# A change to a kernel

A Trainium2 kernel in raw Bass. Each change is traced through the code before it is run; then its result is given, and at the end why.

## The inputs

From the reference program:

~~~python
D_MODEL = 1024
BATCH = 1
SEQ = 512
DEPTH = 2
CHUNK = 64
GDN_HEADS = 8
GDN_DK = 128
GDN_DV = 128
GDN_CONV = 4
GDN_QK = GDN_HEADS * GDN_DK
GDN_V = GDN_HEADS * GDN_DV
GDN_IN = 2 * GDN_QK + 2 * GDN_V + 2 * GDN_HEADS
GDN_DT_MIN = 1e-3
GDN_DT_MAX = 1e-1
S5_GROUP = 16
S5_GROUPS = D_MODEL // S5_GROUP
S5_STATE = 64
S5_DT_MIN = 1e-3
S5_DT_MAX = 1e-1
D_FF = 11 * D_MODEL // 4
N_EXPERTS = 8
TOP_K = 2
D_FF_EXPERT = D_FF // 2
N_EVEN = (DEPTH + 1) // 2
N_ODD = DEPTH // 2
ALPHA = (2 * DEPTH) ** 0.25
BETA_INIT = (8 * DEPTH) ** -0.25
LN_EPS = 1e-5
NORM_EPS = 1e-6
HEAD_DIM = 64
A_HEADS = 6
A_NOPE = 64
A_ROPE = 32
A_V = 64
Q_LORA = 768
KV_LORA = 256
ROPE_THETA = 10000.0
B_HEADS = 6
DILATED_PATTERNS = ((128, 1), (512, 4), (2048, 16))
C_HEADS = 4
IDX_HEADS = 8
IDX_DIM = 64
TOPK_MAX = 256
Q_BLOCK = 128
A_WIDTH = A_HEADS * A_V
B_WIDTH = B_HEADS * HEAD_DIM
C_WIDTH = C_HEADS * HEAD_DIM
MIX_WIDTH = A_WIDTH + B_WIDTH + C_WIDTH
N_ALIBI = B_HEADS + C_HEADS
def setup_inputs(seed=0):
    out = dict(first_inputs(seed))
    for name, value in second_inputs(seed + 1).items():
        if name != "x":
            out[name + "_2"] = value
    return out
def setup_inputs(seed=0):
    import zlib
    import numpy as np
    out = dict(_drawn_inputs(seed))
    spreads = {}
    factors = {'gdn_norm_g': 6.693,
     's5_lam_re': 8.0,
     's5_lam_im': 3.652,
     's5_log_dt': 3.563,
     's5_b_re': 4.418,
     's5_b_im': 4.339,
     's5_c_re': 4.316,
     's5_c_im': 4.614,
     'moe_b_router': 8.0,
     'b_ada_2': 6.07,
     'q_norm_g_2': 8.0,
     'kv_norm_g_2': 8.0,
     'w_uk_2': 2.756}
    for name, (base, spread) in spreads.items():
        noise = np.random.default_rng([zlib.crc32(name.encode()), seed]).standard_normal(out[name].shape)
        drawn = base * np.exp(spread * noise) if base else spread * noise
        out[name] = jnp.asarray(drawn.astype(out[name].dtype))
    for name, factor in factors.items():
        out[name] = (out[name] * factor).astype(out[name].dtype)
    return out
~~~

## The kernel

This version passes the check below. Parts that the changes do not touch are left out, as marked.

~~~python
from contextlib import ExitStack
import numpy as np
import concourse.bass as bass
from concourse import mybir
F32 = mybir.dt.float32
F32R = mybir.dt.float32r
ALU = mybir.AluOpType
ACT = mybir.ActivationFunctionType
AX_X = mybir.AxisListType.X
P = 128
D = 1024
KD = D // P
# ... lines 13 to 27 left out
EXPERTS = 8
ALL = slice(None)
RING = 4
RING_COLS = 2080
UP_COLS = 256
class Weights:
    def __init__(self, ring, ring_r, loaded, used):
        self.ring, self.ring_r, self.loaded, self.used = ring, ring_r, loaded, used
        self.tiles, self.first, self.size, self.holds = [], {}, {}, {}
# ... lines 37 to 40 left out
    def plan(self, stage, sources):
        self.first[stage], self.size[stage] = len(self.tiles), len(sources)
# ... lines 43 to 46 left out
    def view(self, index, lo=False):
        src, slot, _ = self.tiles[index]
        k, n = src.shape[1], src.shape[2]
        return (self.ring_r if lo else self.ring)[:, slot, 0:k * n].rearrange("p (k n) -> p k n", n=n)
    def flat(self, stage, i):
        src, slot, _ = self.tiles[self.first[stage] + i]
        return [r[:, slot, 0:src.shape[1] * src.shape[2]] for r in (self.ring, self.ring_r)]
    def arrived(self, eng, stage, i):
        _, slot, ready = self.tiles[self.first[stage] + i]
        eng.wait_ge(self.loaded[slot], ready)
    def take(self, pe, stage, i):
        self.arrived(pe, stage, i)
        return self.view(self.first[stage] + i)
    def leave(self, matmul, stage, i):
        matmul.then_inc(self.used, 1)
        self.n_released += 1
        self.released[self.first[stage] + i] = self.n_released
# ... lines 64 to 66 left out
    def fill(self, sp, stage):
# ... lines 68 to 80 left out
        if stage in self.first:
            self.passed = self.first[stage] + self.size[stage]
# ... lines 83 to 92 left out
        self.loads, self.after = None, None
# ... lines 94 to 132 left out
class SplitTiles:
# ... lines 134 to 144 left out
    def split_hi(self, act, j):
# ... lines 146 to 150 left out
        if j >= 2:
            act.wait_ge(W.used, W.released[W.first[self.name] + j - 2])
# ... lines 153 to 166 left out
    def take(self, pe, j):
        lo = self.W.view(self.W.first[self.name] + j, True)
# ... lines 169 to 172 left out
def three_pass(nc, out, left, right, first, last, leave=None):
    (lh, ll), (rh, rl) = left, right
    m = nc.tensor.matmul(out, lh, rh, start=first, stop=False)
# ... lines 176 to 615 left out
def gdn_conv(prog, name, dests, taps, hi, conv, sq, sums):
# ... lines 617 to 619 left out
    with ExitStack() as own:
        padded = prog.sbuf(name + "_padded", [P, 2, PAD + S], own)
        with Stage(prog, name) as st:
            product, copied = st.counter("product"), st.counter("copied")
            convolved, activated = st.counter("convolved"), st.counter("activated")
            zeroed, dve_link = st.counter("zeroed"), st.counter("dve_link")
# ... lines 626 to 628 left out
            def _(pool):
                nc.gpsimd.memset(padded[:, :, 0:PAD], 0.0).then_inc(zeroed, 1)
# ... lines 631 to 675 left out
            def _(dve):
                link = linker(dve, dve_link)
                dve.wait_ge(zeroed, 1)
# ... lines 679 to 863 left out
def gdn_inverse(prog, name, h0, beta, am, pair, inv_t, prod):
# ... lines 865 to 875 left out
    with Stage(prog, name) as st:
# ... lines 877 to 879 left out
        corner_ready, placed = st.counter("corner_ready"), st.counter("placed")
# ... lines 881 to 958 left out
        def _(act):
# ... lines 960 to 962 left out
            for i in range(HG):
                act.wait_ge(updated, N - HG + i + 1)
                for rows in (low, high):
                    nc.scalar.activation(full(i, rows)[:, :, rows], blocks(pair[rows, i, W:2 * W]), ACT.Copy).then_inc(placed, 1)
            for i in range(HG):
                act.wait_ge(corner_ready, i + 1)
                nc.scalar.activation(full(i, low)[:, :, high], blocks(ps[low, HG + i, 0:W]), ACT.Copy, scale=-1.0
                                     ).then_inc(placed, 1)
# ... lines 971 to 1161 left out
GROUPS, GC, GP = 64, 16, 64
PAIRS = GROUPS // 2
STEP = P // GC
NJ = S // STEP
# ... lines 1166 to 1170 left out
GSTEP = 8
# ... lines 1172 to 1179 left out
class S5Constants:
    def __init__(self, prog, own):
        self.par = prog.sbuf("s5_par", [P, KD + 3 * PAIRS + STEP + 1], own)
# ... lines 1183 to 1185 left out
        self.bbar = prog.sbuf("s5_bbar", [P, 2, PAIRS, GC], own)
        self.pw = prog.sbuf("s5_pow", [P, 2, STEP + 1, PAIRS], own)
        self.a8 = prog.sbuf("s5_a8", [P, 2, 2, PAIRS], own)
class Parameters:
    QUADS = 4
    FIRST_SPLIT, PER_SPLIT = 9, 2
    BLOCKS = 3 * D // P
    def __init__(self, prog, st, inp, s5):
# ... lines 1194 to 1200 left out
        self.c, self.b, self.tmp = (room[:, i * D:(i + 1) * D].rearrange("p (r q c) -> p r q c", r=2, c=GC) for i in range(3))
        n = self.QUADS * (STEP + 1) * GC
        self.q, self.q_tmp = (room[:, D + a * n:D + b * n].rearrange("p (r q i c) -> p r q i c", q=self.QUADS, c=GC, i=STEP + 1)
                              for a, b in ((0, 2), (2, 3)))
        self.row = room[:, 3 * D:4 * D]
        spare = prog.weights.ring[:, RAW, :]
        self.w = spare[:, 0:12 * PAIRS].rearrange("p (a q) -> p a q", q=PAIRS)
        self.ang = spare[:, 12 * PAIRS:(12 + 3 * (STEP + 1)) * PAIRS].rearrange("p (a i q) -> p a i q", a=3, q=PAIRS)
# ... lines 1209 to 1223 left out
    def blocks_at(self, split):
        first = (split - self.FIRST_SPLIT) * self.PER_SPLIT
        return range(max(first, 0), min(max(first + self.PER_SPLIT, 0), DEPTH * self.BLOCKS))
# ... lines 1227 to 1272 left out
    def angles(self, dve):
# ... lines 1274 to 1279 left out
        rep = [P, STEP + 1, PAIRS]
# ... lines 1281 to 1291 left out
    def poles(self, dve):
# ... lines 1293 to 1322 left out
        rep = [P, PAIRS, GC]
# ... lines 1324 to 1330 left out
        for r in range(2):
            nc.vector.tensor_copy(a8[:, 0, r, :], pow_re[:, STEP, :])
        ts(a8[:, 1, 0, :], pow_im[:, STEP, :], -1.0, None, ALU.mult)
        link(nc.vector.tensor_copy(a8[:, 1, 1, :], pow_im[:, STEP, :]))
        dve.sem_inc(self.poles_done, 1)
    def output_powers(self, dve, n):
# ... lines 1337 to 1339 left out
        shape = [P, self.QUADS, STEP + 1, GC]
# ... lines 1341 to 1371 left out
def load_turned(prog, sp, u_blk, f):
    groups = P // GC
    src = prog.u_dram[f].rearrange("(g c) (i j) -> i c g j", c=GC, j=NJ)
    for i in range(STEP):
        sp.dma_start(u_blk[i * GC:(i + 1) * GC, f * groups:(f + 1) * groups, :], src[i]).then_inc(prog.u_landed, 16)
def s5_project(prog, name, u_feat, u_blk, pow_re, pow_im, bbar, p_t):
# ... lines 1378 to 1380 left out
    with ExitStack() as own:
        tmp = prog.sbuf(name + "_tmp", [P, 2, PAIRS, GC], own)
        with Stage(prog, name) as st:
# ... lines 1384 to 1397 left out
            def _(act):
                def copy_out(f):
                    act.wait_ge(proj.product, f + 1)
                    nc.scalar.activation(u_feat[:, f].rearrange("p i j -> p j i"),
                                         proj.out(f).rearrange("p (j i) -> p j i", i=STEP), ACT.Copy).then_inc(proj.act_copied, 1)
# ... lines 1403 to 1425 left out
def s5_tables(prog, name, p_t, into, u_blk, e_all):
    nc, ps, ident = prog.nc, prog.ps, prog.ident
    jobs = [(r, q0) for r in range(2) for q0 in range(0, PAIRS, 4)]
    with Stage(prog, name) as st:
# ... lines 1430 to 1436 left out
        def _(pe):
# ... lines 1438 to 1443 left out
            pe.wait_ge(prog.u_landed, 16 * STEP * KD)
            for n in range(8):
# ... lines 1446 to 1448 left out
                for q in range(8 * b, 8 * b + 8):
                    for gp in range(2):
                        m = nc.tensor.matmul(ps[gp * GP:(gp + 1) * GP, n, (q % 8) * NJ:(q % 8 + 1) * NJ],
                                             into[:, r, q, gp * GP:(gp + 1) * GP], u_blk[:, PAIRS * gp + q, :],
# ... lines 1453 to 1467 left out
                nc.scalar.activation(*e_out(n), ACT.Copy)
        @st.vector
        def _(dve):
            for i in range(1, len(jobs), 2):
                dve.wait_ge(turned, i + 1)
                nc.vector.tensor_copy(*turned_out(i)).then_inc(dve_copied, 1)
            for n in range(1, 8, 2):
                dve.wait_ge(product, n + 1)
                nc.vector.tensor_copy(*e_out(n))
BACK = [(t, STEP - 1 - t) for t in range(STEP)]
def real_powers(prog, dve, link, x, pow_re, pow_im, out, taus, tmp):
    nc = prog.nc
    for tau, at in taus:
        re, im = (p[:, tau, :].unsqueeze(2).to_broadcast([P, PAIRS, GC]) for p in (pow_re, pow_im))
        nc.vector.tensor_tensor(tmp[:, 0], x[:, 0], re, ALU.mult)
        link(nc.vector.tensor_tensor(tmp[:, 1], x[:, 1], im, ALU.mult))
        link(nc.vector.tensor_tensor(out[:, at], tmp[:, 0], tmp[:, 1], ALU.subtract))
def imaginary_powers(prog, eng, tmp, link, x, pow_re, pow_im, out, taus):
    for tau, at in taus:
        re, im = (p[:, tau, :].unsqueeze(2).to_broadcast([P, PAIRS, GC]) for p in (pow_re, pow_im))
        eng.tensor_tensor(tmp[:, 0], x[:, 0], im, ALU.mult)
        link(eng.tensor_tensor(tmp[:, 1], x[:, 1], re, ALU.mult))
        link(eng.tensor_tensor(out[:, at], tmp[:, 0], tmp[:, 1], ALU.add))
def s5_layer(prog, inp, s5):
    nc, ps, W = prog.nc, prog.ps, prog.weights
    with ExitStack() as own:
        def new(name, shape, c=own):
            return prog.sbuf(name, shape, c)
        u_feat = new("s5_ufeat", [P, KD, STEP, NJ])
        with ExitStack() as core:
            pw, bbar = s5.pw, s5.bbar
            u_blk = new("s5_ublk", [P, GROUPS, NJ], core)[:, :, :]
            he = new("s5_he", [P, 2, NJ * 2 * PAIRS], core)
            h_all = he[:, 0, :].rearrange("p (j r q) -> p j r q", r=2, q=PAIRS)
            e_all = he[:, 1, :].rearrange("p (j r q) -> p j r q", r=2, q=PAIRS)
            p_t = he[:, :, :].rearrange("p r (q i c) -> p r q i c", q=PAIRS, c=GC)
            layer_norm(prog, "ffn_ln", inp["ln_gb"][1])
            s5_project(prog, "s5_u", u_feat, u_blk, pw[:, 0], pw[:, 1], bbar, p_t)
            with ExitStack() as phase:
                into = new("s5_into", [P, 2, PAIRS, P], phase)
                s5_tables(prog, "s5_tables", p_t, into, u_blk, e_all)
            with ExitStack() as phase:
                q_re, q_im = (new(f"s5_q{r}", [P, PAIRS, STEP + 1, GC], phase) for r in range(2))
                room = prog.x_free.rearrange("p k n -> p (k n)")
                n_steps, n_powers = 3 * BLOCKS * 2 * PAIRS, 2 * BLOCK * 2 * PAIRS
                steps = room[:, 0:n_steps].rearrange("p (a b n) -> p a b n", a=3, n=2 * PAIRS)
                powers = room[:, n_steps:n_steps + n_powers].rearrange("p (a b n) -> p a b n", a=2, n=2 * PAIRS)
                spare = room[:, n_steps + n_powers:n_steps + n_powers + 2 * BLOCK * 2 * PAIRS].rearrange(
                    "p (a b n) -> p a b n", a=2, n=2 * PAIRS)
                s5_scan(prog, h_all, e_all, s5.a8, steps, powers, spare, bbar, q_re, q_im, u_blk)
                s5_outputs(prog, "s5_outputs", q_re, q_im, h_all)
        s5_gelu(prog, u_feat, s5.d_skip)
BLOCKS = 8
BLOCK = NJ // BLOCKS
def block_powers(prog, pool, link, a8, x, tmp, out_re, out_im):
    nc = prog.nc
    tt = nc.gpsimd.tensor_tensor
    def part(n, r):
        return x[:, n - 1, r * PAIRS:(r + 1) * PAIRS]
    def parts(n0, n1, r):
        return x[:, n0 - 1:n1 - 1, r * PAIRS:(r + 1) * PAIRS]
    nc.gpsimd.tensor_copy(part(1, 0), a8[:, 0, 0, :])
    link(nc.gpsimd.tensor_copy(part(1, 1), a8[:, 1, 1, :]))
    n = 1
    while n < BLOCK:
        shape = [P, n, PAIRS]
        re, im = parts(1, n + 1, 0), parts(1, n + 1, 1)
        top_re, top_im = (part(n, r).unsqueeze(1).to_broadcast(shape) for r in range(2))
        t = [tmp[:, i * (BLOCK // 2):i * (BLOCK // 2) + n, j * PAIRS:(j + 1) * PAIRS] for i in range(2) for j in range(2)]
        tt(t[0], re, top_re, ALU.mult)
        tt(t[1], im, top_im, ALU.mult)
        tt(t[2], re, top_im, ALU.mult)
        link(tt(t[3], im, top_re, ALU.mult))
        tt(parts(n + 1, 2 * n + 1, 0), t[0], t[1], ALU.subtract)
        link(tt(parts(n + 1, 2 * n + 1, 1), t[2], t[3], ALU.add))
        n *= 2
    for r in range(2):
        nc.gpsimd.tensor_copy(out_re[:, :, r * PAIRS:(r + 1) * PAIRS], x[:, :, 0:PAIRS])
    nc.gpsimd.tensor_scalar(out_im[:, :, 0:PAIRS], x[:, :, PAIRS:], -1.0, None, ALU.mult)
    return nc.gpsimd.tensor_copy(out_im[:, :, PAIRS:], x[:, :, PAIRS:])
# ... lines 1548 to 1561 stand in the diff
        return x.rearrange("p (g b) n -> p b g n", b=2)[:, gp]
    with Stage(prog, name) as st:
        link_sem, pool_link = st.counter("dve_link"), st.counter("pool_link")
        q_landed = [st.counter(f"q_landed_{s}") for s in range(NS)]
        powers_ready = st.counter("powers_ready")
        zeroed, lag_ready, lag_copied = st.counter("zeroed"), st.counter("lag_ready"), st.counter("lag_copied")
# ... lines 1568 to 1573 stand in the diff
                pe.wait_ge(q_landed[s], 32)
                if s >= 2:
                    pe.wait_ge(lag_copied, s - 1)
                for g in range(GSTEP):
                    q, gp = divmod(s * GSTEP + g, 2)
                    rows = slice(gp * GP, (gp + 1) * GP)
                    out = ps[0:GC, 2 * (s % 2) + gp, (g // 2) * P:(g // 2 + 1) * P]
                    nc.tensor.matmul(out, bbar[rows, 0, q, :], flat_steps(q_re[rows, q, 0:STEP, :]), start=True, stop=False)
                    m = nc.tensor.matmul(out, bbar[rows, 1, q, :], flat_steps(q_im[rows, q, 0:STEP, :]), start=False, stop=True)
                m.then_inc(lag_ready, 1)
            def within(s):
                pe.wait_ge(placed[s % HOMES], 16 * STEP * (s // HOMES + 1))
                if s >= 2:
                    pe.wait_ge(y_copied, s - 1)
                for pair in range(QUAD):
                    for gp in range(2):
                        out = ps[gp * GP:(gp + 1) * GP, 4 + 2 * (s % 2) + gp, pair * P:(pair + 1) * P]
                        m = nc.tensor.matmul(out, u_blk[:, PAIRS * gp + s * QUAD + pair, :], mix[s % HOMES][:, 2 * pair + gp, :],
                                             start=True, stop=True)
                m.then_inc(y_ready, 1)
            for s in range(LEAD):
                lags(s)
            for s in range(NS):
                if s + LEAD < NS:
                    lags(s + LEAD)
                within(s)
        @st.scalar
# ... lines 1601 to 1611 stand in the diff
                act.wait_ge(y_ready, s + 1)
                for gp in range(2):
                    m = nc.scalar.activation(*y_part(ps, y, s, gp), ACT.Copy)
# ... lines 1615 to 1624 stand in the diff
            tt = nc.vector.tensor_tensor
            shape = [P, BLOCKS, 2 * PAIRS]
            one_re, one_im = (a8[:, i].rearrange("p r q -> p (r q)").unsqueeze(1).to_broadcast(shape) for i in range(2))
            link(nc.vector.tensor_copy(h[:, :, 1, :], e[:, :, 0, :]))
            for i in range(1, BLOCK):
                y, out = h[:, :, i, :], h[:, :, i + 1, :] if i + 1 < BLOCK else total
                tt(t0, y, one_re, ALU.mult)
                tt(t1[:, :, RE], y[:, :, IM], one_im[:, :, RE], ALU.mult)
                link(tt(t1[:, :, IM], y[:, :, RE], one_im[:, :, IM], ALU.mult))
                link(tt(t0, t0, e[:, :, i, :], ALU.add))
                link(tt(out, t0, t1, ALU.add))
            nc.vector.memset(h[:, 0, 0, :], 0.0)
            link(nc.vector.tensor_copy(h[:, 1, 0, :], total[:, 0, :]))
            dve.wait_ge(powers_ready, 1)
            block_re, block_im = powers[:, 0, BLOCK - 1, :], powers[:, 1, BLOCK - 1, :]
            for b in range(1, BLOCKS - 1):
                y = h[:, b, 0, :]
                tt(t0[:, 0, :], y, block_re, ALU.mult)
                tt(t1[:, 0, RE], y[:, IM], block_im[:, RE], ALU.mult)
                link(tt(t1[:, 0, IM], y[:, RE], block_im[:, IM], ALU.mult))
                link(tt(t0[:, 0, :], t0[:, 0, :], total[:, b, :], ALU.add))
                link(tt(h[:, b + 1, 0, :], t0[:, 0, :], t1[:, 0, :], ALU.add))
            for b0, b1 in ((1, 5), (5, BLOCKS)):
                n = b1 - b0
                shape = [P, n, BLOCK - 1, 2 * PAIRS]
                w0, w1 = (wide[:, a, 0:n * (BLOCK - 1) * 2 * PAIRS].rearrange("p (b i n) -> p b i n", b=n, n=2 * PAIRS)
                          for a in range(2))
                def carry(cols):
                    return h[:, b0:b1, 0, cols].unsqueeze(2).to_broadcast([P, n, BLOCK - 1, cols.stop - cols.start])
                def power(part, cols):
                    return powers[:, part, 0:BLOCK - 1, cols].unsqueeze(1).to_broadcast([P, n, BLOCK - 1, cols.stop - cols.start])
                every = slice(0, 2 * PAIRS)
                tt(w0, carry(every), power(0, every), ALU.mult)
                tt(w1[:, :, :, RE], carry(IM), power(1, RE), ALU.mult)
                link(tt(w1[:, :, :, IM], carry(RE), power(1, IM), ALU.mult))
                link(tt(w0, w0, w1, ALU.add))
                link(tt(h[:, b0:b1, 1:, :], h[:, b0:b1, 1:, :], w0, ALU.add))
        @st.sync
        def _(sp):
            for s in range(NS):
                qs = slice(s * QUAD, (s + 1) * QUAD)
# ... lines 1666 to 1679 stand in the diff
            for b in range(HOMES):
                nc.gpsimd.memset(mix[b], 0.0).then_inc(zeroed, 1)
            block_powers(prog, pool, link, a8, spare[:, 1], spare[:, 0], powers[:, 0], powers[:, 1]).then_inc(powers_ready, 1)
def flat_steps(x):
    return x.rearrange("p i c -> p (i c)")
def y_part(ps, y, s, gp):
    rows, n = slice(gp * GP, (gp + 1) * GP), GSTEP // 2
    return (y[rows, s * n:(s + 1) * n],
            ps[rows, 4 + 2 * (s % 2) + gp, :].rearrange("p (q i c) -> p q i c", i=STEP, c=GC))
def s5_outputs(prog, name, q_re, q_im, h_all):
    nc, ps = prog.nc, prog.ps
    y = prog.scratch.rearrange("p (i q c) -> p q i c", i=STEP, c=GC)
    NS, QUAD = GROUPS // GSTEP, GSTEP // 2
    with Stage(prog, name) as st:
        y_ready, y_added = st.counter("y_ready"), st.counter("y_added")
        @st.tensor
        def _(pe):
            for s in range(NS):
                if s >= 2:
                    pe.wait_ge(y_added, s - 1)
                for pair in range(QUAD):
                    q = s * QUAD + pair
                    for r, x in enumerate((q_re, q_im)):
                        for gp in range(2):
                            rows = slice(gp * GP, (gp + 1) * GP)
                            out = ps[rows, 4 + 2 * (s % 2) + gp, pair * P:(pair + 1) * P]
                            m = nc.tensor.matmul(out, h_all[rows, :, r, q], flat_steps(x[rows, q, 1:STEP + 1, :]),
                                                 start=(r == 0), stop=(r == 1))
                m.then_inc(y_ready, 1)
        @st.vector
        def _(dve):
            for s in range(NS):
                dve.wait_ge(y_ready, s + 1)
                for gp in range(2):
                    here, more = y_part(ps, y, s, gp)
                    m = nc.vector.tensor_tensor(here, more, here, ALU.add)
                m.then_inc(y_added, 1)
def s5_gelu(prog, u_feat, d_skip):
    nc, ps = prog.nc, prog.ps
    with ExitStack() as own:
        y_feat = prog.sbuf("s5_yfeat", [P, KD, STEP, NJ], own)
        hid = prog.sbuf("s5_hid", [P, KD, S], own)
        y = prog.scratch.rearrange("p (i n) -> p i n", i=STEP)
        with Stage(prog, "s5_gelu") as st:
            turned, skipped = st.counter("turned"), st.counter("skipped")
            activated, hi_done = st.counter("activated"), st.counter("hi_done")
            jobs = [(qb, ih) for qb in range(KD // 2) for ih in range(2)]
            features = [gp * KD // 2 + qb for qb in range(KD // 2) for gp in range(2)]
            @st.tensor
            def _(pe):
                for n, (qb, ih) in enumerate(jobs):
                    for i in range(4):
                        m = nc.tensor.transpose(ps[:, n, i * P:(i + 1) * P], y[:, 4 * ih + i, qb * P:(qb + 1) * P], prog.ident)
                    m.then_inc(turned, 1)
            @st.vector
            def _(dve):
                def split_lo(n):
                    f = features[n]
                    dve.wait_ge(hi_done, n + 1)
                    nc.vector.tensor_tensor(prog.x_lo[:, f, :], hid[:, f, :], prog.x_hi[:, f, :].bitcast(F32), ALU.subtract)
                for n, (qb, ih) in enumerate(jobs):
                    dve.wait_ge(turned, n + 1)
                    bank = ps[:, n, :].rearrange("p (i g j) -> p g i j", g=2, j=NJ)
                    for gp in range(2):
                        f, steps = gp * KD // 2 + qb, slice(4 * ih, 4 * ih + 4)
                        nc.vector.scalar_tensor_tensor(out=y_feat[:, f, steps, :], in0=u_feat[:, f, steps, :],
                                                       scalar=d_skip[:, f:f + 1], in1=bank[:, gp],
                                                       op0=ALU.mult, op1=ALU.add).then_inc(skipped, 1)
                    if qb and ih:
                        split_lo(2 * qb - 2)
                        split_lo(2 * qb - 1)
                split_lo(KD - 2)
                split_lo(KD - 1)
            @st.scalar
            def _(act):
                for n, f in enumerate(features):
                    act.wait_ge(skipped, 4 * (n // 2 + 1))
                    nc.scalar.activation(hid[:, f, :].rearrange("p (j i) -> p i j", i=STEP), y_feat[:, f], ACT.Gelu
                                         ).then_inc(activated, 1)
                    act.wait_ge(activated, n + 1)
# ... lines 1760 to 1778 left out
class PartStream:
# ... lines 1780 to 1792 left out
    def raw(self, j):
        return self.flat(self.prog.weights.ring, j % RAW, j)
    def load(self, sp, e, j):
# ... lines 1796 to 1802 left out
        sp.dma_start(self.view(self.prog.weights.ring, j % RAW, j), src.rearrange("a (k p) n -> p (a k) n", p=P)
# ... lines 1804 to 1960 left out
def sparse_parts(prog, st, buf, w1, w3, w2, gates, place, chosen, table, table_landed):
# ... lines 1962 to 2101 left out
    def vector(dve):
        link = linker(dve, link_sem)
        def make_pick(e):
            for t in range(NT):
                ins = nc.vector.tensor_scalar(pick[:, t, :], iota, place[:, t, bass.ds(e, 1)], None, ALU.is_equal)
# ... lines 2107 to 2116 left out
        def find_homes():
            pl, ch = place[:, :, 0:EXPERTS], chosen
# ... lines 2119 to 2250 left out
def moe_experts(prog, name, w, gates, place, chosen, flag):
# ... lines 2252 to 2254 left out
    with ExitStack() as own:
# ... lines 2256 to 2265 left out
        with Stage(prog, name) as st:
            table_landed = st.counter("table_landed")
            sparse = sparse_parts(prog, st, buf, *w, gates, place, chosen, table[:, :], table_landed)
# ... lines 2269 to 2292 left out
def router(prog, inp, gates, place, left, flag):
    nc, ps, W = prog.nc, prog.ps, prog.weights
    FILL, TAKEN = -3.0e38, -2.0e38
    with ExitStack() as own:
# ... lines 2297 to 2325 left out
        with Stage(prog, "s5_glu") as st:
# ... lines 2327 to 2347 left out
            def _(pe):
# ... lines 2349 to 2386 left out
                first = tiles.take(pe, j)
                pe.wait_ge(multiplied, NT * (LAST - 1))
                multiply(j, 0, first, j - 1)
                multiply(j, 1, first)
# ... lines 2391 to 2393 left out
                multiply(j, 2, first)
                multiply(j + 1, 2, second)
                turn(0)
                multiply(j, 3, first)
# ... lines 2398 to 2419 left out
            def _(dve):
# ... lines 2421 to 2502 left out
                link(nc.vector.memset(place[:, :, EXPERTS:], -1.0))
                pl = place[:, :, 0:EXPERTS]
# ... lines 2505 to 2554 left out
def moe_layer(prog, inp):
    with ExitStack() as own:
        gates, place = (prog.sbuf(n, [P, NT, EXPERTS + 1], own) for n in ("moe_gates", "moe_place"))
        chosen = prog.sbuf("moe_chosen", [P, NT, PAD], own)
        flag = own.enter_context(prog.nc.sbuf_tensor("moe_fits", [P, 1], I32))
        router(prog, inp, gates[:, :, 0:EXPERTS], place, chosen, flag)
        moe_experts(prog, "moe", (inp["moe_w1"][0], inp["moe_w3"][0], inp["moe_w2"][0]), gates, place,
# ... lines 2562 to 2625 left out
class Projection:
# ... lines 2627 to 2659 left out
    def multiply(self, pe, i, ks, leave_at=0):
# ... lines 2661 to 2667 left out
        lo = self.W.view(self.W.first[self.name] + tile, True)
# ... lines 2669 to 2702 left out
class Units:
    NS = 3
# ... lines 2705 to 2723 left out
    def turn(self, pe, u):
# ... lines 2725 to 2727 left out
        for b in range(self.keys(u) // P):
            bs = slice(b * P, (b + 1) * P)
            m = self.nc.tensor.transpose(self.ps[:, 2 + u % 2, bs], self.s_sb[:, u % self.NS, bs], self.prog.ident)
# ... lines 2731 to 2757 left out
    def read_scores(self, dve, link, u):
        h, t = self.units[u]
        w, (scale, table, loaded, selected) = self.keys(u), self.heads[h][3:7]
        x, mx, neg = self.s_sb[:, u % self.NS, 0:w], self.small[:, u % 4, 0:1], self.small[:, u % 4, 1:2]
# ... lines 2762 to 2764 left out
        if u >= self.NS:
            dve.wait_ge(self.pt_ready, u - self.NS + 1)
# ... lines 2767 to 2777 left out
    def weigh(self, act, u):
        h, t = self.units[u]
        x = self.s_sb[:, u % self.NS, 0:self.keys(u)]
# ... lines 2781 to 2791 left out
    def normalise(self, dve, link, u):
        x = self.s_sb[:, u % self.NS, 0:self.keys(u)]
# ... lines 2794 to 2841 left out
        before = sum(g[0] <= WI_TILE for g in groups)
# ... lines 2843 to 3218 left out
def attention_layer(prog, inp, l, last):
# ... lines 3220 to 3223 left out
    with ExitStack() as own:
        gate = new("gate", [P, KD, S], own)
        choice = Selection(prog, gate[:, :, :].rearrange("p k n -> p (k n)"), new("top", [P, 8], own)[:, :])
        mem = new("s_sb", [P, Units.NS, S], own), new("p_t", [P, 2, S], own), new("att_small", [P, 4, 4], own)
        with ExitStack() as first:
            c_all = new("c_all", [P, KD, S], first)
# ... lines 3230 to 3306 left out
def plan_rest(prog, W, inp):
    W.plan("s5_u", col_tiles(inp["s5_w_in"][0], UP_COLS))
    prog.q_dram = prog.nc.dram_tensor("s5_q", (P, 2, PAIRS, STEP + 1, GC), F32).ap()
# ... lines 3310 to 3334 left out
def lay_out_rest(f, arr, rep):
# ... lines 3336 to 3338 left out
    vec = [lanes(f["s5_lam_re"][0]), lanes(f["s5_lam_im"][0]),
           lanes(np.broadcast_to(f["s5_log_dt"][0][:, None], (GROUPS, GP)))]
    arr["s5_par"] = np.concatenate([f["s5_d"][0].reshape(KD, P).T] + vec + [rep(np.arange(STEP + 1, dtype=np.float32))], axis=1)
# ... lines 3342 to 3369 left out
def build(nc, inp, out):
    with ExitStack() as ctx:
# ... lines 3372 to 3374 left out
        def twins(name, shape):
            with ExitStack() as first:
                plain = prog.sbuf(name, shape, first)
            return plain, ctx.enter_context(nc.sbuf_tensor(name + "_r", shape, F32R))
        ring, ring_r = twins("ring", [P, RING, RING_COLS])
        loaded = [ctx.enter_context(nc.semaphore(f"weights_loaded_{i}")) for i in range(RING)]
        used = ctx.enter_context(nc.semaphore("weights_used"))
        W = prog.weights = Weights(ring, ring_r, loaded, used)
# ... lines 3383 to 3447 left out
~~~

## The check

Each version is built for the chip and then run in the instruction-level simulator with its race detector on. The run must end, and the outputs must be finite and agree with the reference within bounds. A version can fail by a data race, a semaphore race, a deadlock, NaN or inf, wrong values, a read of memory that it has not written, or a refusal by the build. The simulator fills memory that was never written with NaN and refuses most reads of bytes that still belong to an earlier tile. The race detector takes semaphore waits and drains, with what follows from them, as order. Queue order serves between TensorE's matmuls and transposes, except in the row-tile case below; on another engine it does not order a compute instruction's write after an earlier compute instruction's read, whatever the distance. It also counts as data races, when nothing orders them, two engines on one PSUM bank and 32-partition quadrant, reads included; two matmuls from different row tiles of one tiling mode into one bank and quadrant; and two Pool instructions in which different Q7 cores both read or both write the same 16 partitions, the cores being counted from each operand's start partition. A wait on an engine's compute instruction covers its earlier compute instructions. Most reads of SBUF or PSUM bytes last written under another tensor's name are refused, padding included.

## Change 1, to the kernel above

~~~diff
--- before.py
+++ after.py
@@ -1548,14 +1548,15 @@
 def s5_scan(prog, h_all, e_all, a8, steps, powers, spare, bbar, q_re, q_im, u_blk):
     nc, ps = prog.nc, prog.ps
     name = "s5_scan"
-    LEAD, HOMES = 2, 6
+    LEAD, HOMES, LANES = 4, 6, 4
     h, e = (x.rearrange("p (b i) r q -> p b i (r q)", i=BLOCK) for x in (h_all, e_all))
     t0, t1, total = (steps[:, i] for i in range(3))
     wide = prog.x_feat.rearrange("p k n -> p (k n)").rearrange("p (a n) -> p a n", a=2)
     MIX = GSTEP * P
     ring = prog.weights.ring
     mix = [ring[:, b // 2, (b % 2) * MIX:(b % 2 + 1) * MIX].rearrange("p (g n) -> p g n", n=P) for b in range(HOMES)]
-    lag = [ring[0:GC, HOMES // 2, b * MIX:(b + 1) * MIX].rearrange("p (g n) -> p g n", n=P) for b in range(2)]
+    lag = [ring[32 * (s % LANES):32 * (s % LANES) + GC, HOMES // 2, s // LANES * MIX:(s // LANES + 1) * MIX].rearrange(
+        "p (g n) -> p g n", n=P) for s in range(GROUPS // GSTEP)]
     y = prog.scratch.rearrange("p (i q c) -> p q i c", i=STEP, c=GC)
     NS, QUAD = GROUPS // GSTEP, GSTEP // 2
     def of_parity(x, gp):
@@ -1568,6 +1569,14 @@
         placed = [st.counter(f"placed_{b}") for b in range(HOMES)]
         y_ready, y_copied = st.counter("y_ready"), st.counter("y_copied")
         RE, IM = slice(0, PAIRS), slice(PAIRS, 2 * PAIRS)
+        def place(queue, s, first):
+            queue.wait_ge(zeroed, min(s + 1, HOMES))
+            queue.wait_ge(lag_copied, s + 1)
+            if s >= HOMES:
+                queue.wait_ge(y_ready, s - HOMES + 1)
+            for i in range(first, STEP, 2):
+                n = (STEP - i) * GC
+                queue.dma_start(mix[s % HOMES][i * GC:(i + 1) * GC, :, i * GC:], lag[s][:, :, 0:n]).then_inc(placed[s % HOMES], 16)
         @st.tensor
         def _(pe):
             def lags(s):
@@ -1601,11 +1610,8 @@
         def _(act):
             def copy_lags(s):
                 act.wait_ge(lag_ready, s + 1)
-                if s >= 2:
-                    b = s - 2
-                    act.wait_ge(placed[b % HOMES], 16 * STEP * (b // HOMES + 1))
                 for gp in range(2):
-                    m = nc.scalar.activation(of_parity(lag[s % 2], gp),
+                    m = nc.scalar.activation(of_parity(lag[s], gp),
                                              ps[0:GC, 2 * (s % 2) + gp, :].rearrange("p (g n) -> p g n", n=P), ACT.Copy)
                 m.then_inc(lag_copied, 1)
             def copy_y(s):
@@ -1615,10 +1621,15 @@
                 m.then_inc(y_copied, 1)
             for s in range(LEAD):
                 copy_lags(s)
+                place(act, s, 1)
             for s in range(NS):
                 if s + LEAD < NS:
                     copy_lags(s + LEAD)
+                    if s + LEAD < HOMES:
+                        place(act, s + LEAD, 1)
                 copy_y(s)
+                if s + HOMES < NS:
+                    place(act, s + HOMES, 1)
         @st.vector
         def _(dve):
             link = linker(dve, link_sem)
@@ -1666,14 +1677,7 @@
                 for r, dst in enumerate((q_re, q_im)):
                     sp.dma_start(dst[:, qs, :, :], prog.q_dram[:, r, qs]).then_inc(q_landed[s], 16)
             for s in range(NS):
-                sp.wait_ge(zeroed, min(s + 1, HOMES))
-                sp.wait_ge(lag_copied, s + 1)
-                if s >= HOMES:
-                    sp.wait_ge(y_ready, s - HOMES + 1)
-                for i in range(STEP):
-                    n = (STEP - i) * GC
-                    sp.dma_start(mix[s % HOMES][i * GC:(i + 1) * GC, :, i * GC:], lag[s % 2][:, :, 0:n]
-                                 ).then_inc(placed[s % HOMES], 16)
+                place(sp, s, 0)
         @st.gpsimd
         def _(pool):
             link = linker(pool, pool_link)
~~~

### Trace

1. Hunks in order.
 - Hunk 1: `LEAD` goes from 2 to 4 and `LANES` = 4 is new. `lag` becomes eight views of ring slot 3 at partitions 32*(s%4), where it had two views at partition 0.
 - Hunk 2: a new helper `place(queue, s, first)` waits on `zeroed`, `lag_copied` and, for s >= 6, `y_ready`. It then issues DMAs for i = first, first+2, ..., each adding 16 to `placed[s % HOMES]`.
 - Hunk 3 (ACT): `copy_lags` loses its wait on `placed` and writes `lag[s]`.
 - Hunk 4 (ACT): `place(act, ...)` is added in the prologue, after `copy_lags(s + LEAD)` when s + LEAD < 6, and after `copy_y(s)` for s + 6.
 - Hunk 5 (SP): the inline wait and DMA loop becomes `place(sp, s, 0)`.

2. Constants. GROUPS = 64 and GSTEP = 8, so NS = 8 and QUAD = 4. P = 128 and GC = 16, so STEP = 8. MIX = 8*128 = 1024. `mix[0..5]` fills ring slots 0, 1 and 2, two per slot, columns 0:1024 and 1024:2048. `RING_COLS` is 2080, so 2048 fits.

3. Do the new `lag` views overlap? s = 0: partitions 0:16, columns 0:1024. s = 3: partitions 96:112, columns 0:1024. s = 4: partitions 0:16, columns 1024:2048. s = 7: partitions 96:112, columns 1024:2048. HOMES // 2 = 3, so all are in slot 3. They are eight disjoint regions, none shared with `mix`. No allocation grows.

4. Removed wait in `copy_lags`: it protected `lag[s % 2]` from being overwritten while the DMAs of s-2 still read it. Each `lag[s]` is now written once in the stage, so no write follows a read of it. The removal closes on the disjoint regions in step 3.

5. Is the ACT operand legal? The copy reads PSUM partitions 0:16 and writes SBUF partitions 32*(s%4) to +16, starting at 0, 32, 64 or 96. Both operands have 16 partitions, with dim 0 carrying the partitions as the Trainium skill on SBUF demands. The output is fp32 with 4-byte alignment. The Trainium skill does not say that ScalarE must start input and output on one quadrant, and nothing printed refuses it.

6. PSUM for `lags(s)`: banks 2*(s%2)+gp, that is 0 and 1 for even s, 2 and 3 for odd s. For s = 2, `pe.wait_ge(lag_copied, s - 1)` needs 1, which is the copy of s = 0. For s = 4 it needs 3, covering s = 2; for s = 7 it needs 6, covering s = 5. With LEAD = 4 the guard still follows the index and not the lead, so bank reuse is ordered. `within` uses banks 4 to 7 and is untouched.

7. Do `placed` counts still total correctly? `place(sp, s, 0)` issues i = 0, 2, 4, 6 and `place(act, s, 1)` issues i = 1, 3, 5, 7. That is 8 DMAs of 16, or 128. `within(s)` waits for 16*8*(s//6+1) = 128 for s < 6 and 256 for s = 6, 7. The second round on home 0 starts only after `y_ready` >= 1, after `within(0)` has passed its wait for 128, so no later increment can fill the first count. Source for i = 7 is `lag[s][:, :, 0:16]` into rows 112:128, columns 112:128 of each group: shapes match.

8. Are the ACT DMAs ordered behind their producer? `place` has `queue.wait_ge(lag_copied, s + 1)`, which fires on completion of the second activation, and that wait covers the earlier one. The `zeroed` wait of min(s+1, 6) orders the memset of home s. So data order in the helper is sound where the waits can be met.

9. Can every wait be met on ACT's in-order queue? Run ACT by hand.
 - Prologue s = 0: `copy_lags(0)` raises `lag_copied` to 1; `place(act, 0, 1)` needs 1. Met.
 - Prologue s = 1, 2, 3: counts 2, 3, 4 against needs 2, 3, 4. Met. PE issues `lags(2)` after count 1 and `lags(3)` after count 2, so both arrive.
 - Main s = 0: `s + LEAD` = 4 < 8, `copy_lags(4)` raises the count to 5. 4 < 6, so `place(act, 4, 1)` needs 5. Met.
 - `copy_y(0)` waits `y_ready` >= 1. PE has run `lags(4)` (needs `lag_copied` 3) and `within(0)` needs `placed[0]` = 128, with 64 from ACT and 64 from SP. Met.
 - Still s = 0: `if s + HOMES < NS` is 6 < 8, so `place(act, 6, 1)` runs. It waits `zeroed` >= 6, then `queue.wait_ge(lag_copied, s + 1)` with s = 6: it needs 7.

10. Who can raise `lag_copied` from 5 to 7? The only increment is `m.then_inc(lag_copied, 1)` in `copy_lags`, on ACT itself. `copy_lags(5)` belongs to main trip s = 1 and `copy_lags(6)` to trip s = 2. Both stand behind the blocked wait in ACT's own stream. The lead is 4 while the placing distance is 6, so on trip s ACT has copied s+5 blocks and asks for s+7. Nothing closes this: ACT stops for ever.

11. The other queues at that point. PE can finish `lags(5)` (needs 4) and `within(1)`, then `lags(6)` (needs 5) and `within(2)` and `lags(7)` needs 6, which never comes. `within(2)` at s = 2 needs `y_copied` >= 1, which `copy_y(0)` gave; PE reaches `lags(7)` at s = 3 and stops. SP needs `lag_copied` 6 for `place(sp, 5, 0)` and stops there. No queue can release ACT.

12. Is anything else met before it? The memsets are by Pool and each home is guarded. The q loads on SP come before its placing loop, and `q_landed[s]` is waited by PE as before. The DVE scan shares none of the ring regions in the printed lines. Who loads slot 3 before and after this stage is in left-out lines, but the slot and columns used are the same, with only further partitions of it.

13. Weighing. The new lanes, the split of DMAs over two queues and the PSUM guards hold. The ACT wait for `lag_copied` >= 7 after only five copies is certain on every schedule, since both sides are on one in-order queue. The forecast is a deadlock in `s5_scan`, on ACT's first main trip.

Verdict before the run: it deadlocks (chance of passing: 2 in 100).

### Result

The version deadlocked.

~~~text
DeadlockException: Deadlock detected!
simulate(): machine quiescent with 40 timeline(s) still parked — deadlock:
  The program has branches, so an instruction said to be still to come may never run.
  Core 0: SP is stuck at I-9602 (DMACopy, kernel.py:1579): even_13 (Sem113) is 5 and must be >= 6. ACT I-9340 (Activation, kernel.py:1614) would add 1, but comes 6 instructions a
~~~

## Trying a fix

Steps 9 to 11 found it: `even_13`, at 5 where SP must see 6, fits `lag_copied`, and the ACT activation named is the one in `copy_lags`; the message is cut. A repair must place block s + LEAD right after its own copy, keeping `LEAD` = 4.

~~~diff
--- before.py
+++ after.py
@@ -1626,9 +1626,6 @@
                 if s + LEAD < NS:
                     copy_lags(s + LEAD)
-                    if s + LEAD < HOMES:
-                        place(act, s + LEAD, 1)
+                    place(act, s + LEAD, 1)
                 copy_y(s)
-                if s + HOMES < NS:
-                    place(act, s + HOMES, 1)
         @st.vector
         def _(dve):
~~~

ACT now places blocks 6 and 7 on trips 2 and 3, just after `copy_lags(6)` and `copy_lags(7)`. Their `y_ready` needs, 1 and 2, were already met by `copy_y(0)` and `copy_y(1)`. Each block is still placed once per queue, so `placed` totals 128 and then 256. No space is added. The remaining risk is a fault hidden behind the deadlock, such as other use of ring slot 3's further partitions in left-out lines; it seems small. Chance of passing: 90 in 100.

The patched version passed the check.

The run confirms that the cycle is gone and that it hid no second fault that the check finds; the patched version was not run on a chip. The patch cures the fault and keeps lanes, lead and split, giving up only some look-ahead for ACT's rows of blocks 6 and 7. That a repair must place block s + LEAD "right after its own copy" is too strong: by the code, with `LEAD` = 4, `place(act, s + LEAD, 1)` after `copy_y(s)` would also stand behind `copy_lags(s + LEAD)`; that was not run.

## Why change 1 failed

The deciding rule comes from the code: an engine may not wait on a count that only its own later instructions raise. Before the change SP alone waited on `lag_copied` to place a block, while ACT went on copying, so that wait never stood in front of its own producer.

A chip would hang too: the Trainium skill on debugging hangs lists unsatisfiable semaphore waits as a cause.

The trace in hindsight. Steps 9 and 10 decided it: five copies done, seven demanded, the sole producer behind the wait. Step 11's stop of SP agrees with the message.

Step 5 inferred that ScalarE may read partitions 0:16 and write from 32, 64 or 96. Step 12 left the other users of ring slot 3 to left-out lines. The patched version keeps both the lanes and the split of DMAs over SP and ACT and passed, which settles these for the simulator only.

To carry over. When waits and DMA issues are moved onto the engine that also produces what they wait for, compare the two look-ahead distances trip by trip: the awaited index must already have been produced earlier in that engine's own stream.
